# A change to a kernel

A Trainium2 kernel in Tile. Each change is traced through the code before it is run; then its result is given, and at the end why.

## The inputs

From the reference program:

~~~python
D_MODEL = 2048
BATCH = 1
SEQ = 512
DEPTH = 1
HEAD_DIM = 64
A_HEADS = 8
A_WIDTH = A_HEADS * HEAD_DIM
DILATED_PAIRS = ((128, 1), (512, 4), (2048, 16))
B_WIDTH = 512
CONV_WIDTH = 31
C_Q_HEADS = 16
C_KV_HEADS = 2
C_WIDTH = C_Q_HEADS * HEAD_DIM
C_WINDOW = 128
MIX_WIDTH = A_WIDTH + B_WIDTH + C_WIDTH
IN_WIDTHS = (A_WIDTH, A_WIDTH, A_WIDTH,
             B_WIDTH, B_WIDTH,
             C_WIDTH, C_KV_HEADS * HEAD_DIM, C_KV_HEADS * HEAD_DIM)
IN_WIDTH = sum(IN_WIDTHS)
D_FF = -(-(8 * D_MODEL) // (3 * 256)) * 256
BLOCK = 128
EPS = 1e-6
kernel_name = "hybrid_dilated_conformer_swa_sink_block"
_drawn_inputs = setup_inputs
def setup_inputs(seed: int = 0) -> dict:
    key = jax.random.key(seed)
    ks = jax.random.split(key, 17)
    f32 = jnp.float32
    nrm = lambda k, shp: jax.random.normal(k, shp, dtype=f32)
    return {
        "x": nrm(ks[0], (BATCH, SEQ, D_MODEL)),
        "norm1_g": 1.0 + 0.02 * nrm(ks[1], (DEPTH, D_MODEL)),
        "w_in": nrm(ks[2], (DEPTH, D_MODEL, IN_WIDTH)) * D_MODEL ** -0.5,
        "a_q_g": 1.0 + 0.02 * nrm(ks[3], (DEPTH, HEAD_DIM)),
        "a_k_g": 1.0 + 0.02 * nrm(ks[4], (DEPTH, HEAD_DIM)),
        "conv_w": nrm(ks[5], (DEPTH, CONV_WIDTH, B_WIDTH)) * CONV_WIDTH ** -0.5,
        "conv_b": 0.02 * nrm(ks[6], (DEPTH, B_WIDTH)),
        "conv_ln_g": 1.0 + 0.02 * nrm(ks[7], (DEPTH, B_WIDTH)),
        "conv_ln_b": 0.02 * nrm(ks[8], (DEPTH, B_WIDTH)),
        "c_q_g": 1.0 + 0.02 * nrm(ks[9], (DEPTH, HEAD_DIM)),
        "c_k_g": 1.0 + 0.02 * nrm(ks[10], (DEPTH, HEAD_DIM)),
        "c_sinks": 0.5 * nrm(ks[11], (DEPTH, C_Q_HEADS)),
        "w_out": nrm(ks[12], (DEPTH, MIX_WIDTH, D_MODEL)) * MIX_WIDTH ** -0.5,
        "norm2_g": 1.0 + 0.02 * nrm(ks[13], (DEPTH, D_MODEL)),
        "w_gate": nrm(ks[14], (DEPTH, D_MODEL, D_FF)) * D_MODEL ** -0.5,
        "w_up": nrm(ks[15], (DEPTH, D_MODEL, D_FF)) * D_MODEL ** -0.5,
        "w_down": nrm(ks[16], (DEPTH, D_FF, D_MODEL)) * D_FF ** -0.5,
    }
def setup_inputs(seed=0):
    import zlib
    import numpy as np
    out = dict(_drawn_inputs(seed))
    spreads = {}
    factors = {'norm1_g': 6.191,
     'a_q_g': 8.0,
     'a_k_g': 8.0,
     'conv_b': 17.287,
     'conv_ln_g': 35.366,
     'conv_ln_b': 36.42,
     'c_q_g': 8.0,
     'c_k_g': 8.0,
     'c_sinks': 200.0,
     'norm2_g': 12.438}
    for name, (base, spread) in spreads.items():
        noise = np.random.default_rng([zlib.crc32(name.encode()), seed]).standard_normal(out[name].shape)
        drawn = base * np.exp(spread * noise) if base else spread * noise
        out[name] = __import__('jax').numpy.asarray(drawn.astype(out[name].dtype))
    for name, factor in factors.items():
        out[name] = (out[name] * factor).astype(out[name].dtype)
    return out
~~~

## The kernel

This version passes the check below. Parts that the changes do not touch are left out, as marked.

~~~python
from collections import defaultdict
from contextlib import ExitStack
import concourse.bass as bass
import concourse.tile as tile
from concourse import mybir
from concourse._compat import with_exitstack
from concourse.masks import make_identity
F32 = mybir.dt.float32
F32R = mybir.dt.float32r
I32 = mybir.dt.int32
AF = mybir.ActivationFunctionType
ALU = mybir.AluOpType
P = 128
T = 512
NT = T // P
D = 2048
KT = D // P
HD = 64
HALF = (slice(0, HD), slice(HD, 2 * HD))
EPS = 1e-6
BIG = -1.0e30
NF = 44
F_CHUNKS = [44]
N_IN = 30
HEAD4 = 4
TAPS = 31
NB = 4
OUT_ORDER = (list(range(16)), [n + o for n in range(6) for o in (0, 8)] + [6, 7, 14, 15])
TAP_TICKS = 1.72
SQ, VD, TD, EV = 3, 4, 2, 1
C_TICKS = (1, 6, 2, 2, 2, 2, 5, 1, 3)
A_TICKS = (0, 8, 2, 1, 3, 1, 3, 1, 2)
PROJ = ("bu0 bg0 bu1 bg1 cv ck cq0 bu2 cq3 cq1 cq5 bu3 cq2 bg2 cq7 "
        "bg3 ak2 cq4 ak0 av0 cq6 aq0 ak1 av1 aq1 av2 aq2 ak3 av3 aq3").split()
ROWS = "c0 c1 c2 c4 c5 c3 c7 c6 a0 a1 b2 b1 b0 b3 a2 a3".split()
N_SLOTS = 75
RAW_PLAIN = "22b sb 21 22a 11 sa 12".split()
RAW_BUFS = 7
RAW_EARLY = 5
SPLIT_BUFS = 3
X_AHEAD = 8
SPLIT_AHEAD = 2
ORDER = (5, 1, 7, 6, 2, 4, 3)
TH = T // 2
NJ = KT // 2
NP = NF // 2
GU_ORDER = [*range(1, 5), *range(6, NP), 0, 5]
STAY = (0, 5)
_A = [0, 0, 0, 0, 1, 2, 3, 4]
_B = [n + 5 for n in range(8)]
_C = [n + 13 for n in range(8)]
DOWN = [(n, *w) for ab in (zip(_A, _B), zip(_B, _C)) for n, w in enumerate(ab)]
DOWN += [(0, 13, 18), *((n, 13 + n, NP + _A[n]) for n in (3, 2, 1, 4, 5, 6, 7)), (0, 18, NP)]
FROM = [min(w[1] for w in DOWN[t:]) for t in range(len(DOWN))]
UP_TO = [max(end, 21 if n == 0 and 13 <= first else 0) for n, first, end in DOWN]
UP_TO = [max(UP_TO[:t + 1]) for t in range(len(DOWN))]
LAST = {n: t for t, (n, _, _) in enumerate(DOWN)}
FIRST = {n: t for t, (n, _, _) in reversed([*enumerate(DOWN)])}
LAID = (5, 7, 6, 4, 3, 1, 2)
C_G1, C_G2, C_CW, C_CB, C_LG, C_LB, C_QK, C_SINK, C_ALL = 0, 16, 32, 156, 160, 164, 168, 172, 188
class Ticks:
    def __init__(self):
        self.now = 0
        self.due = defaultdict(list)
    def after(self, n, fn, *args):
        self.due[self.now + n].append((fn, args))
    def tick(self):
        for fn, args in self.due.pop(self.now, []):
            fn(*args)
        self.now += 1
    def drain(self):
        while self.due:
            self.tick()
class Heads(dict):
    def __init__(self, shared):
        super().__init__()
        self.shared = shared
    def __missing__(self, key):
        return self.shared[key]
@with_exitstack
def kernel_body(ctx: ExitStack, tc: tile.TileContext, xT, wi, wo, wgu, wd, cst_in, outT):
    nc = tc.nc
    cp = ctx.enter_context(tc.tile_pool(name="consts", bufs=1))
    wp = ctx.enter_context(tc.tile_pool(name="weights", bufs=1))
    sp = ctx.enter_context(tc.tile_pool(name="slots", bufs=N_SLOTS))
    ctx.enter_context(tc.manual_schedule())
    psum = {}
    def open_banks(**pools):
        if psum:
            psum.pop("stack").close()
        psum["stack"] = ctx.enter_context(ExitStack())
        for name, bufs in pools.items():
            psum[name] = psum["stack"].enter_context(
                tc.tile_pool(name=f"{name}{len(pools)}", bufs=bufs, space=bass.MemoryType.PSUM))
    open_banks(banks=8)
    ticks = Ticks()
    def slot(name, dt=F32, cols=T):
        return sp.tile([P, cols], dt, name=name, tag="s")
    def bank(name, cols=T):
        return psum["banks"].tile([P, cols], F32, name=name, tag="b")
    units = [wi[0][:, :T], wi[0][:, T:]] + [wi[u] for u in range(1, 2 * N_IN)]
    units += [wo[2 * n + half] for half in range(2) for n in OUT_ORDER[half]]
    entries, works = [], []
    sums = defaultdict(list)
    first_sum = []
    raws, held = {}, {}
    def take(buf, key, n=1024):
        assert buf not in held
        held[buf] = key
        raws[key] = (wp.tile([P, 1024], F32, name=f"w{key}", tag=f"raw{buf}", bufs=1), n)
        return raws[key][0]
    def drop(key):
        for buf in [b for b, k in held.items() if k == key]:
            held.pop(buf)
        return raws.pop(key)
    for u, unit in enumerate(units):
        entries.append((RAW_PLAIN[u % RAW_BUFS], u, [unit]))
        works.append((u, True, nc.vector))
    def group(name, m, n, blocks):
        key = {k: (k, name) for k in ("11", "12", "21", "22", "s")}
        for k in ("21", "22", "11", "12"):
            entries.append((k + "ab"[m] if k == "22" else k, key[k], blocks[k]))
        u = len(works)
        def add(to, a, b, last=None):
            def go():
                if to == a:
                    out = raws[key[to]][0]
                else:
                    out = take("s" + "ab"[m], key[to], n)
                nc.gpsimd.tensor_add(out[:, :n], raws[key[a]][0][:, :n], raws[key[b]][0][:, :n])
                if last:
                    drop(key[last])
            return go
        sums[u - 4].append(add("s", "21", "22"))
        sums[u - 3].append(add("21", "21", "11"))
# ... lines 136 to 139 left out
    for p in GU_ORDER:
        for m in range(2):
            group(f"{'gu'[m]}{p}", m, 1024, {f"{i + 1}{k + 1}": [wgu[4 * (p + i * NP) + 2 * m + k]]
                                             for i in range(2) for k in range(2)})
    def down_block(n, half, first, end):
        parts = [(first, min(end, NP)), (0, end - NP)] if first < NP else [(first - NP, end - NP)]
        return [bass.AP(tensor=wd.tensor, offset=wd.offset + (n * P * NF + half * NP + a) * P,
                        ap=[[NF * P, P], [1, (b - a) * P]]) for a, b in parts if b > a]
    for t, (n, first, end) in enumerate(DOWN):
        group(f"d{t}", t % 2, (end - first) * P, {f"{i + 1}{k + 1}": down_block(n + 8 * i, k, first, end)
                                                  for i in range(2) for k in range(2)})
    splits, nears = {}, {}
    at = {"entry": 0, "split": 0, "use": 0}
    def pump(limit):
        while at["entry"] < len(entries) and len(raws) < limit and entries[at["entry"]][0] not in held:
            buf, key, parts = entries[at["entry"]]
            t, o = take(buf, key, sum(p.shape[-1] for p in parts)), 0
            for part in parts:
                nc.sync.dma_start(t[:, o:o + part.shape[-1]], part)
                o += part.shape[-1]
            at["entry"] += 1
    def near_of(u, t, n):
        if u not in nears:
            nears[u] = psum["high"].tile([P, 1024], F32R, name=f"wn{u}", tag="h")
            nc.scalar.copy(nears[u][:, :n], t[:, :n])
    def split_up_to(i):
        while at["split"] <= min(i, len(works) - 1):
# ... lines 167 to 169 left out
            hi = wp.tile([P, 1024], F32R, name=f"wh{u}", tag="hi", bufs=SPLIT_BUFS)
            lo = wp.tile([P, 1024], F32R, name=f"wl{u}", tag="lo", bufs=SPLIT_BUFS)
            if eng or "high" not in psum:
                eng = eng or nc.vector
                nc.scalar.copy(hi[:, :n], t[:, :n])
                eng.tensor_sub(lo[:, :n], t[:, :n], hi[:, :n].bitcast(F32))
            else:
                near_of(u, t, n)
                near = nears.pop(u)
                nc.scalar.copy(hi[:, :n], t[:, :n])
                nc.vector.tensor_sub(lo[:, :n], t[:, :n], near[:, :n].bitcast(F32))
            splits[u] = (hi, lo)
            at["split"] += 1
    def sums_now():
        for fn in sums.pop(at["use"], ()):
            fn()
    def next_unit(ahead=SPLIT_AHEAD):
        sums_now()
        u = at["use"]
        at["use"] += 1
        split_up_to(u + ahead)
        pump(RAW_EARLY if u < 20 else RAW_BUFS)
        return splits.pop(u)
    def mm3(out, wh, wl, xh, xl, start, stop):
        nc.tensor.matmul(out, wh, xh, start=start, stop=False)
        nc.tensor.matmul(out, wh, xl, start=False, stop=False)
        nc.tensor.matmul(out, wl, xh, start=False, stop=stop)
    cst = cp.tile([P, C_ALL], F32, name="cst")
    nc.scalar.dma_start(cst, cst_in)
    xs = []
    def load_first(k):
        x = slot(f"x{k}")
        nc.sync.dma_start(x, xT[k])
        xs.append(x)
# ... lines 204 to 208 left out
    nhalf = cp.tile([P, 8], F32, name="nhalf")
    nc.vector.memset(nhalf, -0.5)
    early = cp.tile([P, 1], F32, name="early")
    nc.scalar.activation(early, nhalf[:, :1], AF.Square)
    ident = cp.tile([P, P], F32, name="ident")
    make_identity(nc, ident)
    ones = cp.tile([P, 1], F32, name="ones")
    nc.vector.memset(ones, 1.0)
    bones = cp.tile([P, 2], F32, name="bones")
# ... lines 218 to 220 left out
    def col(i):
        return cst[:, i:i + 1]
    def stat_rows(out, src, rhs):
        for i in range(NT):
            nc.tensor.matmul(out[:, i], src[:, i * P:(i + 1) * P], rhs, start=True, stop=True)
    def spread(src4, name, b=None):
        b = bank(name) if b is None else b
        for i in range(NT):
            nc.tensor.transpose(b[:, i * P:(i + 1) * P], src4[:, i:i + 1].to_broadcast([P, P]), ident)
        return b
    def small(name, cols=NT):
        return cp.tile([P, cols], F32, name=name, tag="small", bufs=24)
# ... lines 233 to 235 left out
    gqk = cp.tile([P, 2], F32, name="gqk")
    nsink = cp.tile([P, 16], F32, name="nsink")
    di = slot("di", I32)
    nc.gpsimd.iota(di, pattern=[[-1, T]], base=3 * P, channel_multiplier=1)
    di2 = slot("di2", I32)
    nc.gpsimd.iota(di2[:, :2 * P], pattern=[[-1, 2 * P]], base=P, channel_multiplier=1)
    def masks():
        df, m4, r = slot("df"), slot("m4", I32), slot("r")
        nc.vector.tensor_copy(df, di)
        nc.vector.tensor_single_scalar(m4, di, 3, op=ALU.bitwise_and)
        nc.vector.tensor_scalar(r, m4, 0.0, None, op0=ALU.is_equal)
        nc.vector.scalar_tensor_tensor(mult_a, df, 128.0, r, op0=ALU.is_le, op1=ALU.add)
        nc.vector.tensor_single_scalar(m4, di, 15, op=ALU.bitwise_and)
        nc.vector.tensor_scalar(r, m4, 0.0, None, op0=ALU.is_equal)
        nc.vector.tensor_add(mult_a, mult_a, r)
        nc.vector.scalar_tensor_tensor(mult_a, df, 0.0, mult_a, op0=ALU.is_ge, op1=ALU.mult)
        nc.vector.tensor_scalar(bias_a, mult_a, 0.0, BIG, op0=ALU.is_equal, op1=ALU.mult)
        nc.vector.tensor_copy(df[:, :2 * P], di2[:, :2 * P])
        nc.vector.tensor_scalar(r[:, :2 * P], df[:, :2 * P], 127.0, None, op0=ALU.is_le)
        nc.vector.scalar_tensor_tensor(r[:, :2 * P], df[:, :2 * P], 0.0, r[:, :2 * P], op0=ALU.is_ge, op1=ALU.mult)
        nc.vector.tensor_scalar(bias_c, r[:, :2 * P], 0.0, BIG, op0=ALU.is_equal, op1=ALU.mult)
        for i in range(2):
            nc.vector.scalar_tensor_tensor(gqk[:, i:i + 1], col(C_QK + 2 * i), 8.0, col(C_QK + 2 * i + 1),
                                           op0=ALU.mult, op1=ALU.mult)
        nc.vector.tensor_scalar(nsink, cst[:, C_SINK:C_SINK + 16], -1.0, None, op0=ALU.mult)
    h_hi, h_lo = [], []
    ssum = slot("ssum")
    def scaled(x, g, tag, k):
        hi, lo = slot(f"{tag}h{k}", F32R), slot(f"{tag}l{k}", F32R)
        nc.scalar.activation(hi, x, AF.Copy, scale=g)
        nc.vector.scalar_tensor_tensor(lo, x, g, hi.bitcast(F32), op0=ALU.mult, op1=ALU.subtract)
        return hi, lo
    def add_square(acc, x, k, tag, eng=nc.gpsimd):
        if k == 0:
            nc.scalar.activation(acc, x, AF.Square)
        else:
            sq = slot(f"{tag}{k}")
            nc.scalar.activation(sq, x, AF.Square)
            eng.tensor_add(acc, acc, sq)
    def token_scale(acc, n, name, b=None):
        b = bank(name, NT) if b is None else b
        stat_rows(b[:, :, None], acc, ones)
        v, r = small(name + "v"), small(name + "r")
        nc.vector.tensor_scalar(v, b, 1.0 / n, EPS, op0=ALU.mult, op1=ALU.add)
        nc.gpsimd.tensor_tensor(r, v, nhalf[:, :NT], op=ALU.pow)
        return v, r
    g4 = [bank(f"in{j}") for j in range(HEAD4)]
    h_hl = {}
    for k in range(2):
        h_hl[k] = scaled(xs[k], col(C_G1 + k), "h", k)
        split_up_to(k)
    pump(RAW_EARLY)
    add_square(ssum, xs[0], 0, "sq")
    for k in range(KT):
        if k < 2 or k % 2 == 0:
            wh, wl = next_unit()
            o = 0
        if k + X_AHEAD < KT:
            load_first(k + X_AHEAD)
        if k + 2 < KT:
            h_hl[k + 2] = scaled(xs[k + 2], col(C_G1 + k + 2), "h", k + 2)
        if k + 1 < KT:
            add_square(ssum, xs[k + 1], k + 1, "sq")
        hi, lo = h_hl.pop(k)
        h_hi.append(hi)
        h_lo.append(lo)
        for j in range(HEAD4):
            mm3(g4[j], wh[:, o:o + P], wl[:, o:o + P], hi, lo, k == 0, k == KT - 1)
            o += P
    xs = None
    c64 = cp.tile([P, NT], F32, name="c64")
    r1b = slot("r1b")
    v1, r1 = token_scale(ssum, D, "n1")
    nc.vector.tensor_scalar(c64, v1, HD * EPS, None, op0=ALU.mult)
    masks()
    def project(name):
        b = bank(name)
        for half in range(2):
            wh, wl = next_unit()
            for kk in range(8):
                k = 8 * half + kk
                s = slice(kk * P, (kk + 1) * P)
                mm3(b, wh[:, s], wl[:, s], h_hi[k], h_lo[k], k == 0, k == KT - 1)
                if kk % 2 == 1:
                    ticks.tick()
        return b
    def spread_r1():
        b = spread(r1, "r1s")
        nc.scalar.copy(r1b, b)
    hconv, yconv = {}, {}
    def glu(j, bu, bg):
        t = slot(f"bg{j}")
        nc.vector.tensor_mul(t, bg, r1b)
        nc.scalar.activation(t, t, AF.Sigmoid)
        u = slot(f"bu{j}")
        nc.vector.tensor_mul(u, bu, r1b)
        nc.gpsimd.tensor_mul(u, u, t)
        hconv[j] = u
    def tap(j, i):
        w = TAPS - 1 - i
        c = col(C_CW + j * TAPS + w)
        if i == 0:
            yconv[j] = slot(f"y{j}")
            nc.vector.tensor_scalar(yconv[j], hconv[j], c, col(C_CB + j), op0=ALU.mult, op1=ALU.add)
        else:
            nc.vector.scalar_tensor_tensor(yconv[j][:, i:], hconv[j][:, :T - i], c, yconv[j][:, i:],
                                           op0=ALU.mult, op1=ALU.add)
        if i == TAPS - 1:
            hconv.pop(j)
    ln = {}
    def ln_sum():
        s = slot("lns")
        nc.vector.tensor_add(s, yconv[0], yconv[1])
        nc.vector.tensor_add(s, s, yconv[2])
        nc.vector.tensor_add(s, s, yconv[3])
        ln["s"] = s
    def ln_mean():
        b = bank("lnm", NT)
        stat_rows(b[:, :, None], ln.pop("s"), ones)
        ln["mu"] = small("mu")
        nc.vector.tensor_scalar(ln["mu"], b, 1.0 / 512, None, op0=ALU.mult)
    def ln_center():
        b = spread(ln["mu"], "mus")
        for j in range(NB):
            nc.vector.tensor_sub(yconv[j], yconv[j], b)
    def ln_square():
        ln["s"] = slot("lnv")
        for j in range(NB):
            add_square(ln["s"], yconv[j], j, "lq", nc.vector)
    def ln_var():
        ln["r"] = token_scale(ln.pop("s"), 512, "lv")[1]
    def ln_out(mix):
        b = spread(ln["r"], "lrs")
        for j in range(NB):
            nc.vector.tensor_mul(yconv[j], yconv[j], b)
        for j in range(NB):
            nc.scalar.activation(yconv[j], yconv[j], AF.Silu, bias=col(C_LB + j), scale=col(C_LG + j))
            mix[f"b{j}"] = yconv[j]
    def head_scales(b, name, then):
        raw = slot(name + "raw")
        nc.scalar.copy(raw, b)
        def flip():
            b2 = bank(name + "f")
            for i in range(NT):
                nc.tensor.transpose(b2[:, i * P:(i + 1) * P], raw[:, i * P:(i + 1) * P], ident)
            ticks.after(1, square, b2)
        def square(b2):
            sq = slot(name + "sq")
            nc.scalar.activation(sq, b2, AF.Square)
            ticks.after(1, total, sq)
        def total(sq):
            v = cp.tile([P, NT, 2], F32, name=name + "v", tag="hsv", bufs=3)
            nc.vector.tensor_reduce(v.rearrange("p a b -> p (a b)"), sq.rearrange("p (a b) -> p a b", b=HD),
                                    axis=mybir.AxisListType.X, op=ALU.add)
            nc.vector.tensor_add(v, v, c64[:, :, None].to_broadcast([P, NT, 2]))
            ticks.after(1, power, v)
        def power(v):
            r = cp.tile([P, NT, 2], F32, name=name + "r", tag="hsr", bufs=4)
            nc.gpsimd.tensor_tensor(r, v, nhalf.rearrange("p (a b) -> p a b", b=2), op=ALU.pow)
            then(r)
        ticks.after(SQ, flip)
        return raw
    def do_q(box, b, name):
        def then(r):
            box["rq"] = r
        raw = head_scales(b, name, then)
        box["q at"] = ticks.now + SQ + 4
        q = box["q"] = [slot(f"{name}{h}", F32R) for h in range(2)]
        def high():
            hi = slot(f"{name}hi", F32R)
            nc.scalar.copy(hi, raw)
            ticks.after(1, low, hi)
        def low(hi):
            lo = slot(f"{name}lo", F32R)
            nc.vector.tensor_sub(lo, raw, hi.bitcast(F32))
            for h in range(2):
                nc.sync.dma_start(q[h][HALF[h]].bitcast(F32), hi[HALF[h]].bitcast(F32))
                nc.sync.dma_start(q[h][HALF[1 - h]].bitcast(F32), lo[HALF[h]].bitcast(F32))
        ticks.after(1, high)
    def do_k(box, b, name, gi):
        def then(r):
            ticks.after(2, widen, r)
# ... lines 418 to 420 left out
        def widen(r):
            wide = slot(name + "wide")
            nc.scalar.copy(wide.rearrange("p (a b c) -> p a b c", a=NT, b=2),
                           r[:, :, :, None].to_broadcast([P, NT, 2, HD]))
            ticks.after(1, flip, wide)
        def flip(wide):
            b2 = bank(name + "t")
            for i in range(NT):
                nc.tensor.transpose(b2[:, i * P:(i + 1) * P], wide[:, i * P:(i + 1) * P], ident)
            ticks.after(1, scale, b2)
        def scale(b2):
            for h in range(2):
                both.append(slot(f"{name}{h}"))
                nc.vector.scalar_tensor_tensor(both[h][HALF[h]], raw[HALF[h]], gqk[HALF[h], gi:gi + 1], b2[HALF[h]],
                                               op0=ALU.mult, op1=ALU.mult)
            ticks.after(1, twin)
        def twin():
            for h in range(2):
                nc.sync.dma_start(both[h][HALF[1 - h]], both[h][HALF[h]])
            ticks.after(TD, high)
        def high():
            box["k"] = [(slot(f"{name}h{h}", F32R), slot(f"{name}l{h}", F32R)) for h in range(2)]
            for h in range(2):
                nc.scalar.copy(box["k"][h][0], both[h])
            ticks.after(1, low)
        def low():
            for h, (hi, lo) in enumerate(box["k"]):
                nc.vector.tensor_sub(lo, both[h], hi.bitcast(F32))
    def do_v(box, b, name):
        vs = slot(name + "s")
        nc.vector.tensor_mul(vs, b, r1b)
        def flip():
            b2 = bank(name + "t")
            for i in range(NT):
                nc.tensor.transpose(b2[:, i * P:(i + 1) * P], vs[:, i * P:(i + 1) * P], ident)
            ticks.after(1, high, b2.rearrange("p (a b c) -> p a b c", a=NT, b=2))
        def high(src):
            box["v"] = [slot(f"{name}{h}", F32R).rearrange("p (a b c) -> p a b c", a=NT, b=2) for h in range(2)]
            for h in range(2):
                nc.scalar.copy(box["v"][h][:, :, h], src[:, :, h])
            ticks.after(1, low, src)
        def low(src):
            for h, v in enumerate(box["v"]):
                nc.vector.tensor_sub(v[:, :, 1 - h], src[:, :, h], v[:, :, h].bitcast(F32))
        box["v at"] = ticks.now + VD + 3
        ticks.after(VD, flip)
    UNITS = {
# ... lines 468 to 470 left out
    TBANKS = {
# ... lines 472 to 475 left out
    def attention(kind, box, mix, mi, heads):
# ... lines 477 to 482 left out
        def head(h):
            es = {}
            d = cp.tile([P, 4, NT], F32, name=f"{name}d{h}", tag="soft", bufs=6)
            mx, nm, den, rd = (d[:, i] for i in range(4))
            banks = {}
            def scores(u):
                q = box["q"][h]
                kh, kl = box["k"][h]
                b = banks[u] = bank(f"{name}s{h}{u}")
                for i, k0, n, o in us[u]:
                    qs, ks = slice(i * P, (i + 1) * P), slice(k0, k0 + n)
                    nc.tensor.matmul(b[:, o:o + n], q[:, qs], kh[:, ks], start=True, stop=False)
                    nc.tensor.matmul(b[:, o:o + n], q[:, qs], kl[:, ks], start=False, stop=True)
            def top(u):
                b, rq = banks[u], box["rq"]
                s = slice(us[u][0][0], us[u][-1][0] + 1)
                for i, k0, n, o in reversed(us[u]):
                    nc.vector.tensor_tensor_reduce(b[:, o:o + n], b[:, o:o + n], mask[:, mw - n:],
                                                   op0=ALU.add, op1=ALU.max, scale=1.0, scalar=-3.0e38,
                                                   accum_out=mx[:, i:i + 1])
                nc.vector.scalar_tensor_tensor(nm[:, s], mx[:, s], -1.0, rq[:, s, h], op0=ALU.mult, op1=ALU.mult)
                if kind == "c":
                    nc.vector.tensor_scalar(nm[:, s], nm[:, s], nsink[:, heads[h]:heads[h] + 1], None, op0=ALU.min)
            def exps(u):
                b, rq = banks.pop(u), box["rq"]
                e = es[u] = slot(f"{name}e{h}{u}")
                s = slice(us[u][0][0], us[u][-1][0] + 1)
                for i, k0, n, o in us[u]:
                    acc = dict(accum_out=den[:, i:i + 1]) if kind == "c" else {}
                    nc.scalar.activation(e[:, o:o + n], b[:, o:o + n], AF.Exp, bias=nm[:, i:i + 1],
                                         scale=rq[:, i, h:h + 1], **acc)
                if kind == "c":
                    nc.scalar.activation(mx[:, s], nm[:, s], AF.Exp, bias=col(C_SINK + heads[h]))
            def norm(u):
                e = es[u]
                s = slice(us[u][0][0], us[u][-1][0] + 1)
                if kind == "c":
                    nc.vector.tensor_add(den[:, s], den[:, s], mx[:, s])
                else:
                    for i, k0, n, o in us[u]:
                        nc.vector.scalar_tensor_tensor(e[:, o:o + n], e[:, o:o + n], 1.0, mult_a[:, T - n:],
                                                       op0=ALU.mult, op1=ALU.mult, accum_out=den[:, i:i + 1])
                nc.vector.reciprocal(rd[:, s], den[:, s])
                for i, k0, n, o in us[u]:
                    nc.gpsimd.tensor_scalar(e[:, o:o + n], e[:, o:o + n], rd[:, i:i + 1], None, op0=ALU.mult)
            ph, pl = {}, {}
            def block(i, j):
                for u, un in enumerate(us):
                    for ii, k0, n, o in un:
                        if ii == i:
                            f = o + j * P - k0
                            return es[u][:, f:f + P]
            def flip(t):
                b = bank(f"{name}t{h}{t}")
                o = 0
                for j, i0, i1 in TBANKS[kind][t]:
                    for i in range(i0, i1 + 1):
                        nc.tensor.transpose(b[:, o:o + P], block(i, j), ident)
                        o += P
                ticks.after(ev, high, t, b, o)
            def high(t, b, o):
                ph[t] = slot(f"{name}ph{h}{t}", F32R)
                nc.scalar.copy(ph[t][:, :o], b[:, :o])
                ticks.after(EV, low, t, b, o)
            def low(t, b, o):
                pl[t] = slot(f"{name}pl{h}{t}", F32R)
                nc.vector.tensor_sub(pl[t][:, :o], b[:, :o], ph[t][:, :o].bitcast(F32))
            def weigh():
                b = bank(f"{name}o{h}")
                vals = box["v"][h]
                first = True
                for t, tb in enumerate(TBANKS[kind]):
                    o = 0
                    for j, i0, i1 in tb:
# ... lines 557 to 565 left out
            def out_high(b):
                if h == 0:
                    st["mix"] = slot(f"mix_{mi}")
                nc.scalar.copy(st["mix"][HALF[h]], b[HALF[1 - h]])
                ticks.after(EV, out_rows, b)
            def out_rows(b):
                m = st["mix"]
                nc.vector.tensor_add(m[HALF[h]], m[HALF[h]], b[HALF[h]])
                if h == 1:
                    mix[mi] = m
                    if late:
                        ticks.after(1, split_mix, mi)
            at_v = (len(us) - 1) * step + s1 + sx + s2 + fl + len(TBANKS[kind]) - 1 + ev + EV + we
            t0 = max(ticks.now + ready, head_at[0], box["q at"] - s1, box["k at"], box["v at"] - at_v)
            head_at[0] = t0 + every
            t0 -= ticks.now
            for u in range(len(us)):
                tu = t0 + u * step
                ticks.after(tu, scores, u)
                ticks.after(tu + s1, top, u)
                ticks.after(tu + s1 + sx, exps, u)
                ticks.after(tu + s1 + sx + s2, norm, u)
            for t in range(len(TBANKS[kind])):
                ticks.after(t0 + (len(us) - 1) * step + s1 + sx + s2 + fl + t, flip, t)
            ticks.after(t0 + at_v, weigh)
        head(0)
        head(1)
    mix, late = {}, []
    m_hi, m_lo = {}, {}
    def split_mix(name):
        if name not in m_hi:
            m = mix.pop(name)
            hi, lo = slot(f"mh_{name}", F32R), slot(f"ml_{name}", F32R)
            nc.scalar.copy(hi, m)
            nc.vector.tensor_sub(lo, m, hi.bitcast(F32))
            m_hi[name], m_lo[name] = hi, lo
    ticks.after(1, spread_r1)
    ticks.after(2, glu, 0, g4[0], g4[1])
    ticks.after(2, glu, 1, g4[2], g4[3])
    g4 = None
    taps = [(j, i) for j in range(NB) for i in range(TAPS)]
    for n, (j, i) in enumerate(taps):
        ticks.after(3 + int(n * TAP_TICKS), tap, j, i)
    t_ln = 4 + int(len(taps) * TAP_TICKS)
    ticks.after(t_ln, ln_sum)
    ticks.after(t_ln + 2, ln_mean)
    ticks.after(t_ln + 4, ln_center)
    ticks.after(t_ln + 6, ln_square)
    ticks.after(t_ln + 9, ln_var)
    ticks.after(t_ln + 12, ln_out, mix)
    shared = {}
    boxes = {"c": shared}
    part = {}
    for name in PROJ[HEAD4:]:
        kind, what, j = name[0], name[1], name[2:]
        if name == PROJ[-1]:
            for n, row in enumerate(ROWS[:2]):
                ticks.after(4 + n, split_mix, row)
        b = project(name)
        if kind == "b":
            part[what + j] = b
            if what == "g":
                ticks.after(0, glu, int(j), part.pop("u" + j), part.pop("g" + j))
            continue
        if kind == "c":
            box = Heads(shared) if j else shared
        else:
            box = boxes.setdefault(j, {})
        if what == "k":
            do_k(box, b, name, 1 if kind == "c" else 0)
        elif what == "v":
            do_v(box, b, name)
        else:
            do_q(box, b, name)
        if what == "q":
            if kind == "a":
                boxes.pop(j)
            attention(kind, box, mix, kind + j, (int(j), int(j) + 8) if kind == "c" else None)
    b = box = boxes = shared = None
    x2 = {}
    ssum2 = slot("ssum2")
    xr = {}
    def load_x(i):
        if i < KT:
            n = OUT_ORDER[0][i]
            xr[n] = slot(f"xr{n}")
            nc.sync.dma_start(xr[n], xT[n])
    ops = {}
    x2d = {n: tc.dram_tile([P, T], F32, name=f"x2d{n}") for n in range(KT)}
    def halves(t):
        return t[:, :TH], t[:, TH:]
    def operand(q, j, src):
        t = ops[q, j] = slot(f"h{q}_{j}", F32R)
        hi, lo = halves(t)
        nc.scalar.copy(hi, src)
        nc.vector.tensor_sub(lo, src, hi.bitcast(F32))
    h2, tops = {}, {}
    def residual(n, b, half):
        if half == 0:
            t = x2[n] = xr.pop(n)
            nc.vector.tensor_add(t, t, b)
            return
        t = x2[n]
        nc.vector.tensor_add(t, t, b)
        nc.sync.dma_start(x2d[n], t)
        if n < KT - 1:
            ticks.after(0, scale_x2, n)
        else:
            scale_x2(n)
    def scale_x2(n):
        t = x2.pop(n)
        h2[n], sq = slot(f"h2_{n}"), slot(f"sr{n}")
        nc.scalar.activation(h2[n], t, AF.Copy, scale=col(C_G2 + n))
        nc.scalar.activation(sq if n else ssum2, t, AF.Square)
        if n < KT - 1:
            ticks.after(1, add_x2, n, sq)
        else:
            add_x2(n, sq)
    def add_x2(n, sq):
        j = n % NJ
        eng = nc.gpsimd if n < KT - 2 else nc.vector
        if n < NJ:
            tops[j] = slot(f"ta{j}")
            (h11, h12), n1 = halves(h2[j]), tops[j][:, :TH]
            eng.tensor_sub(n1, h11, h12)
            ticks.after(1, operands, j, (1, h11), (5, n1))
        else:
            (h11, h12), (h21, h22) = halves(h2.pop(j)), halves(h2.pop(n))
            ta, tb = tops.pop(j), slot(f"tb{j}")
            n3, (n2, n4) = ta[:, TH:], halves(tb)
            eng.tensor_sub(n3, h12, h22)
            eng.tensor_sub(n2, n3, h11)
            eng.tensor_add(n4, n2, h21)
            soon = n < KT - 1
            ticks.after(soon, operands, j, (7, n3), (6, n2), (2, h21))
            ticks.after(1 + soon, operands, j, (4, n4), (3, h22))
        if n == NJ - 1:
            ticks.after(4, nc.vector.tensor_add, ssum2, ssum2, sq)
        elif n:
            ticks.after(1 if eng is nc.gpsimd else 2, eng.tensor_add, ssum2, ssum2, sq)
    def operands(j, *made):
        for q, src in made:
            operand(q, j, src)
    def split_rows(k):
        for name in ROWS[k:k + 3]:
            if name in mix:
                split_mix(name)
    def first_two(*ns):
        two = [(bank(f"o0_{n}"), *next_unit(SPLIT_AHEAD - i)) for i, n in enumerate(ns)]
        for k in range(8):
            row = ROWS[k]
            while row not in m_hi and row not in mix:
                ticks.tick()
            split_rows(k)
            s = slice(k * P, (k + 1) * P)
            for b, wh, wl in two:
                mm3(b, wh[:, s], wl[:, s], m_hi[row], m_lo[row], k == 0, k == 7)
            ticks.tick()
        for i, n in enumerate(ns):
            residual(n, two[i][0], 0)
            load_x(i + 2)
    load_x(0)
    load_x(1)
    late.append(True)
    for half in range(2):
        for i, n in enumerate(OUT_ORDER[half]):
            if half == 0 and i < 2:
                if i == 0:
                    first_two(*OUT_ORDER[0][:2])
                continue
            if half == 1 and i == 2:
                ticks.drain()
                b = None
                open_banks(banks=4, high=2)
            b = bank(f"o{half}_{n}")
            wh, wl = next_unit()
            if half == 1 and i == KT - 1:
                first_sum.pop()()
            for kk in range(8):
                k = 8 * half + kk
                row = ROWS[k]
                while row not in m_hi and row not in mix:
                    ticks.tick()
                split_rows(k)
                s = slice(kk * P, (kk + 1) * P)
                mm3(b, wh[:, s], wl[:, s], m_hi[row], m_lo[row], kk == 0, kk == 7)
                if kk % 4 == 3 or i == 0 or (half == 1 and n == KT - 1 and kk % 2):
                    ticks.tick()
            if half == 1 and i == KT - 1:
                for u in range(at["split"], at["split"] + 2):
                    near_of(u, *raws[works[u][0]])
            residual(n, b, half)
            if half == 0:
                load_x(i + 2)
                if i >= 8 and ROWS[i] in mix:
                    split_mix(ROWS[i])
        for row in ROWS[8 * half:8 * half + 8]:
            if half == 0:
                m_hi.pop(row), m_lo.pop(row)
    m_hi = m_lo = r1b = mult_a = bias_a = bias_c = None
    r2b = cp.tile([P, 3 * TH], F32, name="r2b")
    R_12, R_21, R_1, R_2 = r2b[:, :T], r2b[:, TH:], r2b[:, :TH], r2b[:, TH:T]
    n2 = {}
    outs = [bank(f"out{i}") for i in range(4)]
    def norm2a():
        n2["b"] = psum["high"].tile([P, 1024], F32, name="n2s", tag="h")
        n2["r"] = token_scale(ssum2, D, "n2", n2["b"][:, :NT])[1]
    def norm2b():
        b = spread(n2["r"], "r2s", n2.pop("b")[:, T:])
        nc.scalar.copy(R_12, b)
        nc.scalar.copy(r2b[:, T:], b[:, :TH])
    acts = {}
    od = {p: tc.dram_tile([P, 7 * T], F32, name=f"od{p}") for p in range(NP)}
    evacs, extras = [], []
    flip = [1]
    def run(queue):
        for fn, *args in queue.pop(0) if queue else ():
            fn(*args)
    def later(n, fn, *args, queue=evacs):
        while len(queue) <= n:
            queue.append([])
        queue[n].append((fn, *args))
    class Block:
        def __init__(self, name, m):
            self.name = name
            self.banks = dict(zip((5, 1, 7, 6), outs if m == 0 else (outs[3], outs[1], outs[2], outs[0])))
            self.banks.update({3: self.banks[5], 4: self.banks[7], 2: self.banks[1]})
        def multiply(self, q, w, xs, first=0, last=True):
            wh, wl = w
            b = self.banks[q]
            at = [(x, slice(j * P, (j + 1) * P)) for j, x in enumerate(xs, first)]
            begin = first == 0 and q in (5, 1, 6, 7)
            for low in ((0, 1) if flip[0] else (1, 0)):
# ... lines 799 to 806 left out
        def both(self, q, out):
            nc.vector.tensor_reduce(out, self.banks[q].rearrange("p (a b) -> p b a", a=2),
                                    axis=mybir.AxisListType.X, op=ALU.add)
        def add(self, q, out, first=None, sign=nc.vector.tensor_add):
            main, rest = halves(self.banks[q])
            sign(out, out if first is None else first, main)
            sign(out, out, rest)
    class Wide(Block):
        def __init__(self, p, m, gate):
            super().__init__(f"{'gu'[m]}{p}", m)
            self.p, self.gate = p, gate
        def done(self, q):
# ... lines 819 to 826 left out
            elif q == 6:
                self.add(6, self.u2, self.u1)
                nc.gpsimd.tensor_sub(self.r[:, :TH], self.r[:, :TH], self.u2)
            elif q == 2:
                self.both(2, self.r[:, TH:])
                self.finish(self.r, self.gate and self.gate.r)
            elif q == 4:
                c21 = self.l[:, TH:]
                main, rest = halves(self.banks[4])
                nc.vector.tensor_sub(c21, main, self.u2)
                nc.vector.tensor_add(c21, c21, rest)
# ... lines 838 to 845 left out
        def finish(self, t, gate):
            nc.gpsimd.tensor_mul(t, t, gate if gate is not None else R_21)
            if gate is None:
                later(0, nc.scalar.activation, t, t, AF.Silu, queue=extras)
                later(1, nc.gpsimd.tensor_mul, t, t, R_21, queue=extras)
        def sums1(self):
            self.gate = None
            self.ta, self.tb = slot(f"{self.name}ta"), slot(f"{self.name}tb")
            (c12, c21), (c22, c11), (n1, n3) = halves(self.l), halves(self.r), halves(self.ta)
            nc.gpsimd.tensor_sub(n1, c11, c12)
            nc.gpsimd.tensor_sub(n3, c12, c22)
        def sums2(self):
            (c12, c21), (c22, c11) = halves(self.l), halves(self.r)
            (n1, n3), (n2, n4) = halves(self.ta), halves(self.tb)
            nc.gpsimd.tensor_sub(n2, n3, c11)
            nc.gpsimd.tensor_add(n4, n2, c21)
        def piece(self, at, src):
            n = src.shape[-1] // TH
            near = psum["high"].tile([P, 1024], F32R, name=f"{self.name}n{at}", tag="h")[:, :n * TH]
# ... lines 865 to 875 left out
        def piece1(self):
            self.piece(0, self.ta)
        def piece2(self):
            self.piece(2, self.tb)
            self.ta = self.tb = None
        def piece3(self):
            self.piece(4, self.r)
        def piece4(self):
            self.piece(6, self.l[:, TH:])
            self.l = self.r = None
    y = {}
    yd = {n: tc.dram_tile([P, T], F32, name=f"yd{n}") for n in range(KT)}
    def load_y(t):
        if t < len(DOWN):
            k = DOWN[t][0]
            for n in (k, k + 8):
                if t > FIRST[k]:
                    y[t, n] = slot(f"y{t}_{n}")
                    nc.sync.dma_start(y[t, n], yd[n])
                if t == LAST[k]:
                    x2[n] = slot(f"x2_{n}")
                    nc.sync.dma_start(x2[n], x2d[n])
    class Down(Block):
        def __init__(self, t):
            super().__init__(f"d{t}", t % 2)
            self.n = DOWN[t][0]
            self.out = outT if t == LAST[self.n] else yd
            self.tail = t == len(DOWN) - 1
            self.first = t == FIRST[self.n]
            pair = (self.n, self.n + 8)
            self.y1, self.y2 = [slot(f"y{t}_{n}") if self.first else y.pop((t, n)) for n in pair]
            if t == LAST[self.n]:
                for n, into in zip(pair, (self.y1, self.y2)):
                    later(1, nc.gpsimd.tensor_add, into, into, x2.pop(n), queue=extras)
        def store(self, n, t, cols):
            def go():
                nc.sync.dma_start(self.out[n][:, cols], t[:, cols])
            if self.tail:
                go()
            else:
                later(0, go, queue=extras)
        def done(self, q):
            one, two = slice(0, TH), slice(TH, T)
            if q == 1:
                self.u = slot(f"{self.name}u")
                self.u1, self.u2 = halves(self.u)
                self.both(1, self.u1)
            elif q == 7:
                if self.first:
                    self.both(7, self.y2[:, two])
                else:
                    self.add(7, self.y2[:, two])
                self.add(5, self.y2[:, two], sign=nc.vector.tensor_sub)
            elif q == 6:
                self.add(6, self.u2, self.u1)
                nc.gpsimd.tensor_sub(self.y2[:, two], self.y2[:, two], self.u2)
                if not self.first:
                    nc.gpsimd.tensor_sub(self.y2[:, one], self.y2[:, one], self.u2)
                    nc.gpsimd.tensor_add(self.y1[:, two], self.y1[:, two], self.u2)
                    self.u = self.u1 = self.u2 = None
                self.store(self.n + 8, self.y2, two)
            elif q != 5:
                t, n, cols = {2: (self.y1, self.n, one), 4: (self.y2, self.n + 8, one), 3: (self.y1, self.n, two)}[q]
                out = t[:, cols]
                if not self.first:
# ... lines 941 to 946 left out
                else:
                    main, rest = halves(self.banks[q])
                    nc.vector.tensor_sub(out, main, self.u2)
                    nc.vector.tensor_add(out, out, rest)
                self.store(n, t, cols)
    def load_act(q, pairs):
        for j in pairs:
            if j in STAY or (q, j) in acts:
                continue
            acts[q, j] = slot(f"a{q}_{j}", F32R)
            at = LAID.index(q)
            nc.sync.dma_start(acts[q, j].bitcast(F32), od[j % NP][:, at * T:(at + 1) * T])
    blk = gate = None
    for g in range(2 * NP + len(DOWN)):
# ... lines 961 to 965 left out
        else:
            n, first, end = DOWN[t]
            blk = Down(t)
        for i, q in enumerate(ORDER):
            sums_now()
            run(evacs)
            w = next_unit()
            if g == 0 and ticks.due:
                for first in (0, NJ // 2):
# ... lines 975 to 984 left out
            if t == -1:
                for j in range(NJ):
                    ops.pop((q, j))
                if i < len(ORDER) - 2:
                    later(1 if i < len(ORDER) - 3 else 3, load_act, ORDER[i + 2], range(*DOWN[0][1:]), queue=extras)
            elif 0 <= t < len(DOWN) - 1:
                for j in range(FROM[t], FROM[t + 1]):
                    acts.pop((q, j))
                later(1, load_act, q, range(UP_TO[t], UP_TO[t + 1]), queue=extras)
            if t >= -1 and i == 3:
# ... lines 995 to 1000 left out
def _layout(i):
# ... lines 1002 to 1006 left out
    at = {"a": {"q": 0, "k": 512, "v": 1024}, "b": {"u": 1536, "g": 2048}, "c": {"k": 3584, "v": 3712}}
    tiles = []
    for name in PROJ:
        kind, what, j = name[0], name[1], int(name[2:] or 0)
        if kind + what == "cq":
            o = 2560 + HD * j
            tiles.append([*range(o, o + HD), *range(o + 8 * HD, o + 9 * HD)])
        else:
            o = at[kind][what] + P * j
            tiles.append(range(o, o + P))
    cols = np.concatenate([np.asarray(list(t)) for t in tiles])
    w = w[:, :, cols].reshape(KT, P, N_IN, P)
    head = w[:, :, :HEAD4].reshape(8, 2, P, HEAD4, P).transpose(0, 2, 1, 3, 4).reshape(8, P, 1024)
    rest = w[:, :, HEAD4:].reshape(2, 8, P, N_IN - HEAD4, P).transpose(3, 0, 2, 1, 4).reshape(-1, P, 1024)
    wi = np.concatenate([head, rest])
    rows = []
    for name in ROWS:
        kind, j = name[0], int(name[1:])
        if kind == "c":
            o = 1024 + HD * j
# ... lines 1027 to 1032 left out
    gu = [f[n][0].reshape(2, 8, P, NF, P).transpose(3, 0, 2, 1, 4) for n in ("w_gate", "w_up")]
    wgu = np.ascontiguousarray(np.stack(gu, axis=1)).reshape(4 * NF, P, 1024)
    wd, at = [], 0
    for n in F_CHUNKS:
        part = f["w_down"][0][at * P:(at + n) * P].reshape(n, P, KT, P)
        wd.append(part.transpose(2, 1, 0, 3).reshape(-1))
        at += n
    wd = np.concatenate(wd).reshape(NF * P, D)
    def per_channel(v, n):
        return v.reshape(n, P).T
    def per_dim(v):
        return np.tile(v, 2)[:, None]
# ... lines 1045 to 1051 left out
    assert cst.shape == (P, C_ALL)
    return {"xT": xT, "wi": wi, "wo": wo, "wgu": wgu, "wd": wd, "cst": np.ascontiguousarray(cst)}
def kernel(**inputs):
    import numpy as np
# ... lines 1056 to 1059 left out
    args = [nc.dram_tensor(n, a.shape, mybir.dt.from_np(a.dtype), kind="ExternalInput").ap()
            for n, a in arrays.items()]
    out = nc.dram_tensor("out_T", (KT, P, T), F32, kind="ExternalOutput").ap()
    with tile.TileContext(nc) as tc:
        kernel_body(tc, *args, out)
    r = run_bass_kernel_spmd(nc, [arrays], core_ids=[0])
    got = r.results[0]["out_T"].reshape(D, T)
    return np.ascontiguousarray(got.T).reshape(1, T, D)
~~~

## The check

Each version is built for the chip and then run in the instruction-level simulator with its race detector on. The run must end, and the outputs must be finite and agree with the reference within bounds. A version can fail by a data race, a semaphore race, a deadlock, NaN or inf, wrong values, a read of memory that it has not written, or a refusal by the build. The simulator fills memory that was never written with NaN and refuses most reads of bytes that still belong to an earlier tile. Tile gives a tile its slot at its first write; tiles of one tag take their slots in the order in which the code first writes them, while other ready work may be reordered; a deadlock over slots is found when the kernel is built.

## Change 1, to the kernel above

~~~diff
--- before.py
+++ after.py
@@ -34,6 +34,7 @@
         "bg3 ak2 cq4 ak0 av0 cq6 aq0 ak1 av1 aq1 av2 aq2 ak3 av3 aq3").split()
 ROWS = "c0 c1 c2 c4 c5 c3 c7 c6 a0 a1 b2 b1 b0 b3 a2 a3".split()
 N_SLOTS = 75
+COLUMN_BANKS = 2
 RAW_PLAIN = "22b sb 21 22a 11 sa 12".split()
 RAW_BUFS = 7
 RAW_EARLY = 5
@@ -86,18 +87,21 @@
     ctx.enter_context(tc.manual_schedule())
     psum = {}
     def open_banks(**pools):
-        if psum:
+        if "stack" in psum:
             psum.pop("stack").close()
         psum["stack"] = ctx.enter_context(ExitStack())
         for name, bufs in pools.items():
             psum[name] = psum["stack"].enter_context(
                 tc.tile_pool(name=f"{name}{len(pools)}", bufs=bufs, space=bass.MemoryType.PSUM))
-    open_banks(banks=8)
+    psum["tiles"] = ctx.enter_context(tc.tile_pool(name="tiles", bufs=COLUMN_BANKS, space=bass.MemoryType.PSUM))
+    open_banks(banks=8 - COLUMN_BANKS)
     ticks = Ticks()
     def slot(name, dt=F32, cols=T):
         return sp.tile([P, cols], dt, name=name, tag="s")
     def bank(name, cols=T):
         return psum["banks"].tile([P, cols], F32, name=name, tag="b")
+    def column(name):
+        return psum["tiles"].tile([P, T], F32, name=name, tag="c")
     units = [wi[0][:, :T], wi[0][:, T:]] + [wi[u] for u in range(1, 2 * N_IN)]
     units += [wo[2 * n + half] for half in range(2) for n in OUT_ORDER[half]]
     entries, works = [], []
@@ -279,7 +283,7 @@
         nc.vector.tensor_scalar(v, b, 1.0 / n, EPS, op0=ALU.mult, op1=ALU.add)
         nc.gpsimd.tensor_tensor(r, v, nhalf[:, :NT], op=ALU.pow)
         return v, r
-    g4 = [bank(f"in{j}") for j in range(HEAD4)]
+    g4 = [(column if j < COLUMN_BANKS - 1 else bank)(f"in{j}") for j in range(HEAD4)]
     h_hl = {}
     for k in range(2):
         h_hl[k] = scaled(xs[k], col(C_G1 + k), "h", k)
@@ -309,7 +313,7 @@
     nc.vector.tensor_scalar(c64, v1, HD * EPS, None, op0=ALU.mult)
     masks()
     def project(name):
-        b = bank(name)
+        b = column(name)
         for half in range(2):
             wh, wl = next_unit()
             for kk in range(8):
@@ -323,14 +327,14 @@
         b = spread(r1, "r1s")
         nc.scalar.copy(r1b, b)
     hconv, yconv = {}, {}
-    def glu(j, bu, bg):
+    def glu_u(j, bu):
+        u = hconv[j] = slot(f"bu{j}")
+        nc.vector.tensor_mul(u, bu, r1b)
+    def glu(j, bg):
         t = slot(f"bg{j}")
         nc.vector.tensor_mul(t, bg, r1b)
         nc.scalar.activation(t, t, AF.Sigmoid)
-        u = slot(f"bu{j}")
-        nc.vector.tensor_mul(u, bu, r1b)
-        nc.gpsimd.tensor_mul(u, u, t)
-        hconv[j] = u
+        nc.gpsimd.tensor_mul(hconv[j], hconv[j], t)
     def tap(j, i):
         w = TAPS - 1 - i
         c = col(C_CW + j * TAPS + w)
@@ -600,8 +604,9 @@
             nc.vector.tensor_sub(lo, m, hi.bitcast(F32))
             m_hi[name], m_lo[name] = hi, lo
     ticks.after(1, spread_r1)
-    ticks.after(2, glu, 0, g4[0], g4[1])
-    ticks.after(2, glu, 1, g4[2], g4[3])
+    for j in range(2):
+        ticks.after(2, glu_u, j, g4[2 * j])
+        ticks.after(2, glu, j, g4[2 * j + 1])
     g4 = None
     taps = [(j, i) for j in range(NB) for i in range(TAPS)]
     for n, (j, i) in enumerate(taps):
@@ -615,7 +620,6 @@
     ticks.after(t_ln + 12, ln_out, mix)
     shared = {}
     boxes = {"c": shared}
-    part = {}
     for name in PROJ[HEAD4:]:
         kind, what, j = name[0], name[1], name[2:]
         if name == PROJ[-1]:
@@ -623,9 +627,7 @@
                 ticks.after(4 + n, split_mix, row)
         b = project(name)
         if kind == "b":
-            part[what + j] = b
-            if what == "g":
-                ticks.after(0, glu, int(j), part.pop("u" + j), part.pop("g" + j))
+            ticks.after(0, glu if what == "g" else glu_u, int(j), b)
             continue
         if kind == "c":
             box = Heads(shared) if j else shared
@@ -698,7 +700,7 @@
             eng.tensor_add(n4, n2, h21)
             soon = n < KT - 1
             ticks.after(soon, operands, j, (7, n3), (6, n2), (2, h21))
-            ticks.after(1 + soon, operands, j, (4, n4), (3, h22))
+            ticks.after(2, operands, j, (4, n4), (3, h22))
         if n == NJ - 1:
             ticks.after(4, nc.vector.tensor_add, ssum2, ssum2, sq)
         elif n:
@@ -711,7 +713,7 @@
             if name in mix:
                 split_mix(name)
     def first_two(*ns):
-        two = [(bank(f"o0_{n}"), *next_unit(SPLIT_AHEAD - i)) for i, n in enumerate(ns)]
+        two = [(column(f"o0_{n}"), *next_unit(SPLIT_AHEAD - i)) for i, n in enumerate(ns)]
         for k in range(8):
             row = ROWS[k]
             while row not in m_hi and row not in mix:
@@ -736,8 +738,8 @@
             if half == 1 and i == 2:
                 ticks.drain()
                 b = None
-                open_banks(banks=4, high=2)
-            b = bank(f"o{half}_{n}")
+                open_banks(banks=4 - COLUMN_BANKS, high=2)
+            b = column(f"o{half}_{n}")
             wh, wl = next_unit()
             if half == 1 and i == KT - 1:
                 first_sum.pop()()
@@ -766,7 +768,7 @@
     r2b = cp.tile([P, 3 * TH], F32, name="r2b")
     R_12, R_21, R_1, R_2 = r2b[:, :T], r2b[:, TH:], r2b[:, :TH], r2b[:, TH:T]
     n2 = {}
-    outs = [bank(f"out{i}") for i in range(4)]
+    outs = [(column if i < COLUMN_BANKS else bank)(f"out{i}") for i in range(4)]
     def norm2a():
         n2["b"] = psum["high"].tile([P, 1024], F32, name="n2s", tag="h")
         n2["r"] = token_scale(ssum2, D, "n2", n2["b"][:, :NT])[1]
~~~

### Trace

1. Hunks in order.
 - `COLUMN_BANKS = 2`: new constant.
 - `open_banks`: tests `"stack" in psum`; new PSUM pool `tiles` (2 buffers); `banks` drops from 8 to 6; new helper `column`, tag `c`.
 - `g4`: `in0` becomes a column, `in1..in3` stay in tag `b`.
 - `project`: its accumulator is a column.
 - `glu` splits into `glu_u` (writes `hconv[j]`) and `glu` (gates it in place); schedule lines follow and `part` is removed.
 - `add_x2`: delay `1 + soon` becomes `2`.
 - `first_two` and the output loop use columns; the second `open_banks` asks for `banks=2, high=2`.
 - `outs[0:2]` are columns, `outs[2:4]` banks.

2. PSUM total. The Trainium skill's PSUM page gives 8 banks of 2 KiB per partition. A column is [128, 512] fp32 = 2048 B, one bank. Phase one: 2 + 6 = 8. Phase two: tiles 2, banks 2, and `high` is two tiles of [P, 1024] fp32 at 4096 B each, so 4 banks: 2 + 2 + 4 = 8. It fits exactly.

3. Does `open_banks` close the wrong thing? `psum["tiles"]` is filled before the first call, so the old `if psum:` would have popped a missing `"stack"`. The new test skips the first call and closes the six-bank pool on the second. `tiles` sits in `ctx`, outside that stack, so columns survive it. Before the second call `ticks.drain()` runs, so every scheduled consumer of tag `b` is emitted before the pool closes.

4. Columns in the first projections. `in0` takes one column. `cv` takes the other; `do_v` reads it with `nc.vector.tensor_mul(vs, b, r1b)` right after the project. `ck` is the third column and needs `in0`'s. Its reader is `glu_u(0)`, due at tick 2. A project calls `ticks.tick()` 8 times, so ticks 0 to 7 fall inside `cv`: tick 1 is `spread_r1`, tick 2 is `glu_u(0)`. The read is therefore emitted before `ck`'s first matmul, and `r1b` is written before it is used.

5. Middle trip. `bu2` is project index 3 of the remaining list. Its reader is scheduled by `ticks.after(0, glu if what == "g" else glu_u, int(j), b)` and emitted at the first tick of `cq3`, after kk = 1. `cq3` writes the other column, and `cq1` wants `bu2`'s. By then `glu_u(2)` is in the Vector queue, behind work that needs only earlier PE output. There is no cycle. The `q` and `k` projects are copied by `nc.scalar.copy(raw, b)` before the next project; `head_scales` and `do_q` capture `raw`, not `b`, in later closures (`do_k` is partly left out).
 Even if the name held it, with the outer `b` still naming the preceding tile at `b = project(name)`, that would make two live columns, and two exist.

6. Does a tap now read `hconv[j]` before the gate is applied? Formerly the key appeared only after gating; now it exists after `glu_u`. For j = 0, 1: `glu_u` and `glu` are both in tick 2, and `tap(0, 0)` is at tick 3. For j = 2: `bg2` is index 9, ending at tick 80, so `glu` runs at tick 80; `tap(2, 0)` is n = 62, at 3 + int(106.64) = 109. For j = 3: `bg3` is index 11, so `glu` is at tick 96; `tap(3, 0)` is n = 93, at 3 + 159 = 162. Every gate is traced before its first tap, and `glu_u` for each j (ticks 32 and 64 for j = 2, 3) precedes its `glu`. The dependency GpSimd to Vector on the slot is tracked by access.

7. Operand legality of the split. `glu_u` on Vector has one PSUM input, `bu`, and one SBUF input. `glu` does the same with `bg`; its GpSimd multiply touches `hconv[j]` and `t`, both SBUF. The Trainium skill's PSUM page bars GpSimd from PSUM and a second Vector PSUM tensor input; neither occurs.

8. SBUF slots. `hconv[2]` and `hconv[3]` are now held from ticks 32 and 64 instead of 80 and 96, so at most two extra of 75 in that window. At that time the 32 h tiles are live but only a few mix rows exist; later phases hold many more mix rows beside the same h tiles and are untouched. The exact total cannot be formed, since `attention` is partly left out; the growth is small.

9. Are six banks enough for attention, transposes and spreads? In the old code `bu2` stayed in tag `b` until `bg2`, and `bu3` until `bg3`, beside the running project: three or four of eight were gone while C heads ran. Those now sit in columns or are evacuated at once. In the A phase the old code had the current project plus the preceding tile named by `b`, again up to two of eight. If release instead comes at the last read, the old spare was seven for much of a project and is now six.
 A rough load for a C head: scores use two banks at a time, flips about two, `weigh` one, a `q` flip one. That is a tight six only if all coincide. The tick tuple's unpacking is left out, so this is the residual risk, with no printed line that exceeds six.

10. Start of the second phase. `first_two` takes two columns at once; `b = box = boxes = shared = None` has dropped the last project, and its `raw` copy is already emitted. Both columns are read by `residual` at the end of `first_two`. From i = 2, `b = column(...)` alternates, with `residual` reading each before the next is made. All accumulations begin with `kk == 0` as start, one group per bank, so no zero region is shared.

11. `outs`. `out0` takes the column of the second-to-last output (n = 14), `out1` that of n = 15; for m = 0 the first writes are at q = 5 and q = 1. The final `residual` reads its column in `nc.vector.tensor_add(t, t, b)`, traced before g = 0. Formerly four outs shared four banks with that same last tile, so one of them already had to follow that read. Now `out1` meets it earlier, at i = 1, still behind a read that waits for nothing later.

12. The delay edit. For n < 15, `1 + soon` was 2 already. For n = 15 it goes from 1 to 2. Needed first: `ops[4, 7]` at ORDER index 5, `ops[3, 7]` at index 6. The final `ssum2` addition is also due at +2 (`eng` is Vector for n = 15), so that tick had to be reached anyway. The loop over g = 0 keeps running while `ticks.due`, with its ticking lines left out. `h22` and `n4` live one tick longer, until the scheduled `operands` call reads them, so their slots are not reused early.

13. Weighing. The riskiest new access is the in-place gating of an `hconv[j]` that exists before its gate; the schedule line `ticks.after(3 + int(n * TAP_TICKS), tap, j, i)` closes it, with 29 and 66 ticks to spare for j = 2, 3. The riskiest resource is the six-bank tag `b`, which during the projections after `cv` has at least what the old code would have left over under held references. No fault stands; a slot deadlock in PSUM is the main residual. The forecast is a pass.

Verdict before the run: it passes the check (chance of passing: 83 in 100).

### Result

The version passed the check.

## Why change 1 passed

A near version deadlocked:

~~~text
DeadlockException: Deadlock detected!
Tile cv_544 (needed by I-551, InstMatmult from kernel.py::198) is waiting for a slot of tag 'c' of pool 'tiles' (bufs=2); all of that tag's slots are held by in0_125, in1_126.
Tile w19_667 (needed by I-668, InstDMACopy from kernel.py::162) is waiting for a slot of tag 'rawsa' of pool 'weights' (bufs=1); all of that tag's slots are held by w12_352.
If the tiles on a line above must be live at the same time, raise bufs= for their tag or give some of them another tag.
  line 1067, in kernel: with tile.TileContext(nc) as tc:
~~~

From that version to this one:

~~~diff
--- before.py
+++ after.py
@@ -284,5 +284,5 @@
         nc.gpsimd.tensor_tensor(r, v, nhalf[:, :NT], op=ALU.pow)
         return v, r
-    g4 = [(column if j < COLUMN_BANKS else bank)(f"in{j}") for j in range(HEAD4)]
+    g4 = [(column if j < COLUMN_BANKS - 1 else bank)(f"in{j}") for j in range(HEAD4)]
     h_hl = {}
     for k in range(2):
@@ -328,12 +328,12 @@
         nc.scalar.copy(r1b, b)
     hconv, yconv = {}, {}
-    def glu(j, bu, bg):
+    def glu_u(j, bu):
+        u = hconv[j] = slot(f"bu{j}")
+        nc.vector.tensor_mul(u, bu, r1b)
+    def glu(j, bg):
         t = slot(f"bg{j}")
         nc.vector.tensor_mul(t, bg, r1b)
         nc.scalar.activation(t, t, AF.Sigmoid)
-        u = slot(f"bu{j}")
-        nc.vector.tensor_mul(u, bu, r1b)
-        nc.gpsimd.tensor_mul(u, u, t)
-        hconv[j] = u
+        nc.gpsimd.tensor_mul(hconv[j], hconv[j], t)
     def tap(j, i):
         w = TAPS - 1 - i
@@ -605,6 +605,7 @@
             m_hi[name], m_lo[name] = hi, lo
     ticks.after(1, spread_r1)
-    ticks.after(2, glu, 0, g4[0], g4[1])
-    ticks.after(2, glu, 1, g4[2], g4[3])
+    for j in range(2):
+        ticks.after(2, glu_u, j, g4[2 * j])
+        ticks.after(2, glu, j, g4[2 * j + 1])
     g4 = None
     taps = [(j, i) for j in range(NB) for i in range(TAPS)]
@@ -620,5 +621,4 @@
     shared = {}
     boxes = {"c": shared}
-    part = {}
     for name in PROJ[HEAD4:]:
         kind, what, j = name[0], name[1], name[2:]
@@ -628,7 +628,5 @@
         b = project(name)
         if kind == "b":
-            part[what + j] = b
-            if what == "g":
-                ticks.after(0, glu, int(j), part.pop("u" + j), part.pop("g" + j))
+            ticks.after(0, glu if what == "g" else glu_u, int(j), b)
             continue
         if kind == "c":
~~~

The easiest place to break was the first column of `project("cv")`. `glu_u` and `glu` read the `in` tiles together with `r1b`. `r1b` comes from `spread_r1`, whose PE transposes run at tick 1, inside `cv`, so they stand behind `cv`'s first matmuls. `tc.manual_schedule()` makes each engine, the PE included, issue its instructions in the order written. If `cv` must wait for an `in` tile's slot, the transposes that would free that slot can never run.

In the near version `column if j < COLUMN_BANKS` gave both slots to `in0` and `in1`. The message names exactly that: `cv_544` waits for tag `c`, held by `in0_125` and `in1_126`. The `rawsa` line is likely a consequence. Here `COLUMN_BANKS - 1` leaves one column for `cv`. `ck` is the first to need `in0`'s, and `glu_u(0)` is emitted at tick 2, within `cv`.

The split of `glu` likely prevents a second cycle (not run). Through `part`, `bu2` and `bu3` would both hold columns when `cq2` asks for one. Now `glu_u` reads each at the next tick.

The deciding rule, that a tile waits until a slot of its tag is free, comes from the message; the order comes from the code.

On a chip. No chip run of this version is shown, and a pass in the simulator leaves that open.

The trace in hindsight. Step 4 decided it: `cv` gets the free column and `ck` follows `glu_u(0)`. It did not say that the `r1b` transposes sit behind `cv` on the PE, which is why a spare column is needed. Step 5 closed the `bu2` case.

Step 9 is false in "three or four of eight were gone while C heads ran": `bu2` and `bu3` were both held beside another running project only during `cq2`, `bg2` and the start of `cq7` (ticks 64 to 80). With one held beside the running project, and perhaps the preceding tile, it was two or three.

Steps 8, 9 and 12 leaned on left-out lines. The pass settles their doubts for this build: 75 slots, six banks of tag `b`, and the operand tick. Step 13 named the gating of `hconv[j]` as the riskiest access and tag `b` as the riskiest resource; the near run points to tag `c`, the columns.

To carry over. When accumulators move to a small PSUM tag of their own, check that the first new tile needs no slot whose reader depends on PE work issued behind that tile's own matmuls. Also count the tiles held across later allocations of the tag.
